# A change to a kernel

A Trainium2 kernel in raw Bass. Each change is traced through the code before it is run; then its result is given, and at the end why.

## The inputs

From the reference program:

~~~python
D_MODEL = 2048
BATCH = 1
SEQ = 256
DEPTH = 2
CHUNK = 64
N_LEFT_CHUNKS = 8
BAND = (N_LEFT_CHUNKS + 1) * CHUNK
A_HEADS = 16
A_HEAD_DIM = 64
A_WIDTH = A_HEADS * A_HEAD_DIM
MAX_REL = 128
N_REL = 2 * MAX_REL + 1
S5_WIDTH = D_MODEL // 2
S5_GROUP = 16
S5_GROUPS = S5_WIDTH // S5_GROUP
S5_STATE = 64
DT_MIN = 0.001
DT_MAX = 0.1
C_HEADS = 16
C_HEAD_DIM = 128
C_WIDTH = C_HEADS * C_HEAD_DIM
Q_BLOCK = 128
EVEN_MIX = A_WIDTH + S5_WIDTH
W_IN_EVEN = 3 * A_WIDTH + S5_WIDTH + A_WIDTH + S5_WIDTH
W_IN_ODD = 3 * C_WIDTH + C_WIDTH + C_HEADS
N_EVEN = (DEPTH + 1) // 2
N_ODD = DEPTH // 2
EPS = 1e-6
N_EVEN_2 = (DEPTH + 1) // 2
N_ODD_2 = DEPTH // 2
NORM_EPS = 1e-6
NEG_INF = -1e30
FORCE_SCORE = 1e30
TINY = 1e-30
D_A = D_MODEL
A_DK = 128
A_HEADS_2 = D_A // 128
A_DV = D_A // A_HEADS_2
A_QK = A_HEADS_2 * A_DK
A_CHUNK = 64
D_B = D_MODEL
B_HEADS = 16
B_DH = D_B // B_HEADS
B_KV = 4
B_HPG = B_HEADS // B_KV
B_KVW = B_KV * B_DH
CMP_LEN = 32
CMP_STRIDE = 16
SEL_LEN = 64
def setup_inputs(seed=0):
    out = dict(first_inputs(seed))
    for name, value in second_inputs(seed + 1).items():
        if name != "x":
            out[name + "_2"] = value
    return out
def setup_inputs(seed=0):
    import zlib
    import numpy as np
    out = dict(_drawn_inputs(seed))
    spreads = {}
    factors = {'norm_even_g': 3.808,
     's5_lambda_re': 64.0,
     's5_lambda_im': 33.88,
     's5_log_dt': 34.128,
     's5_b_re': 47.48,
     's5_b_im': 48.336,
     's5_c_re': 47.368,
     's5_c_im': 48.808,
     'w_glu': 3.265,
     'b_glu': 33.26,
     'norm_odd_g': 8.0}
    for name, (base, spread) in spreads.items():
        noise = np.random.default_rng([zlib.crc32(name.encode()), seed]).standard_normal(out[name].shape)
        drawn = base * np.exp(spread * noise) if base else spread * noise
        out[name] = __import__('jax').numpy.asarray(drawn.astype(out[name].dtype))
    for name, factor in factors.items():
        out[name] = (out[name] * factor).astype(out[name].dtype)
    return out
~~~

## The kernel

This version passes the check below. Parts that the changes do not touch are left out, as marked.

~~~python
from contextlib import ExitStack
import math
import numpy as np
import concourse.bass as bass
from concourse import mybir
F32 = mybir.dt.float32
U32 = mybir.dt.uint32
ALU = mybir.AluOpType
ACT = mybir.ActivationFunctionType
AX_X = mybir.AxisListType.X
P = 128
T = 256
D = 2048
# ... lines 14 to 18 left out
SLOT = TILES * P
HALF_SLOT = SLOT // 2
CREDIT = 12
PAIRS = 8
HEADS = 16
TWO_HEADS = HEADS // 2
GROUPS = 4
HPG = 4
NCMP = 15
N_BLOCKS = GROUPS * NCMP
EARLY_TILES = 7
FIRST_LATE = 18
CMP_LEN, CMP_STRIDE = 32, 16
RGB = 10
# ... lines 33 to 71 left out
class Steps:
    def __init__(self, eng, sem):
        self.eng, self.sem = eng, sem
        self.base, self.n, self.i, self.per = 0, 0, 0, 0
# ... lines 76 to 79 left out
    def settle(self):
        self.eng.wait_ge(self.sem, self.base + self.i * self.per + self.n)
    def enter(self, i, per):
        self.base, self.n, self.i, self.per = self.base + self.n, 0, i, per
    def leave(self, times):
        assert self.n == self.per, f"{self.sem}: {self.n} steps per turn, not {self.per}"
        self.base, self.n, self.i, self.per = self.base + times * self.per, 0, 0, 0
# ... lines 87 to 92 left out
class Fast:
    def __init__(self, ph, pairs, kh, first, one_set=False):
        self.ph, self.pairs, self.kh, self.first, self.one_set = ph, pairs, kh, first, one_set
    def number(self, i, q):
        return self.first + len(self.pairs) * i + q
# ... lines 98 to 104 left out
        ph.base = units
# ... lines 106 to 127 left out
def program(nc, a, out):
    with ExitStack() as ctx:
        def sb(name, shape, dt=F32):
            return ctx.enter_context(nc.sbuf_tensor(name, shape, dt))
        def signal(name):
            s = ctx.enter_context(nc.semaphore(name))
            signals.append(s)
            return s
# ... lines 136 to 144 left out
        def pcol(name, a0=0, width=None):
            c, w = PARAMS[name]
            return par[:, c + a0:c + a0 + (w - a0 if width is None else width)]
# ... lines 148 to 170 left out
        wide_a = sb("wide_a", [P, 8, T])
        wide_b = sb("wide_b", [P, 8, T])
        wide_c = sb("wide_c", [P, 8, T])
# ... lines 174 to 203 left out
        cmp_in = Phase(1, 28, [Load((5, 6, 0, 1, 2, 4, 6, 5)[n], tiles("w_cmp_in", n), SLOT, 7 * (n // 2) + 6 + n % 2)
# ... lines 205 to 207 left out
        nsa = Phase(GROUPS, 42, [Load(n % 4, tiles("w_nsa", n), SLOT, 7 * (n // 2) + 6 + n % 2) for n in range(12)],
# ... lines 209 to 215 left out
        phases = plan([even1, glu, out1, forget, odd1, out2, hgrn, gates, cmp_in, cmp_w1, nsa, out3,
                       rg, out4])
        cmp_w1.loads[0].free0 = cmp_in.base + 1
        fast1, fast2 = Fast(out1, pairs4, 8, 0), Fast(out2, pairs4, 8, 40)
        fast_h = Fast(hgrn, pairs4, 8, 48, True)
        fast_nsa = Fast(nsa, tuple((2 * n, 2 * n + 1, None) for n in range(6)), 8, 48 + 2 * HEADS + GROUPS, True)
        fast_c = Fast(cmp_in, tuple((2 * n, 2 * n + 1, None) for n in range(4)), 8, 48 + 2 * HEADS, True)
        fast_odd = Fast(odd1, tuple((2 * n, 2 * n + 1, None) for n in range(4)), 8, 8, True)
        fast3, fast_rg = Fast(out3, pairs4, 8, 72 + 2 * HEADS + GROUPS), Fast(rg, pairs4, 8, 88 + 2 * HEADS + GROUPS)
        fast4 = Fast(out4, ((0, 1, 2), (3, 4, 5)), 10, 88 + 2 * HEADS + 2 * RGB + GROUPS)
        mix_flat = mix[:, :, :].rearrange("p k t -> p (k t)")
        wides = [w[:, :, :].rearrange("p k t -> p (k t)") for w in (wide_a, wide_b, wide_c)]
# ... lines 228 to 248 left out
        fast_c.spare, fast_c.spare_slots = [wides[2][:, 0:HALF_SLOT], wides[2][:, HALF_SLOT:SLOT],
                                            wides[0][:, 0:HALF_SLOT]], (3, 3, 3)
        compressed_in = wide_b[:, :, :].rearrange("p (b g) t -> p g b t", g=GROUPS)
# ... lines 252 to 290 left out
        wide_b_flat = wide_b[:, :, :].rearrange("p k t -> p (k t)")
# ... lines 292 to 298 left out
        used = ctx.enter_context(nc.semaphore("used"))
# ... lines 300 to 304 left out
        def done(ph, i, unit):
            return ph.base + i * ph.units + unit
# ... lines 307 to 323 left out
        sums_made, forms_made = signal("sums_made"), signal("forms_made")
        first_read, later_read = signal("first_read"), signal("later_read")
# ... lines 326 to 352 left out
        span_ready, decay_ready, w_low, w_high = (signal(n) for n in (
            "span_ready", "decay_ready", "w_low", "w_high"))
        span_low, decay_low = signal("span_low"), signal("decay_low")
        block_made, value_block_made, first_pair_form, last_form_made = (signal(n) for n in (
            "block_made", "value_block_made", "first_pair_form", "last_form_made"))
        near_made, near_picked, near_summed = (signal(n) for n in ("near_made", "near_picked", "near_summed"))
        blocks_made, att_far, att_ready = (signal(n) for n in ("blocks_made", "att_far", "att_ready"))
# ... lines 360 to 366 stand in the diff
        xc_ready, rg_gated, rg_e, rg_log, rg_r, rg_a, rg_v, rg_s, rgg_tanh, rgg_used, rg_mixed = (
            signal(n) for n in ("xc_ready", "rg_gated", "rg_e", "rg_log", "rg_r", "rg_a", "rg_v", "rg_s", "rgg_tanh",
                                "rgg_used", "rg_mixed"))
        sp_in, sp_exp = signal("sp_in"), signal("sp_exp")
        s5 = sb("s5", [P, 4, 36])
        c_in = sb("c_in", [P, 2, P])
        c_tmp = sb("c_tmp", [P, 4, P])
# ... lines 374 to 379 left out
        fl = wide_a[0:16, 0:4, :]
# ... lines 381 to 384 left out
        Kc = sb("Kc", [P, GROUPS * NCMP])
        Vc = sb("Vc", [16, GROUPS, P])
        vc_cur = sb("vc_cur", [P, P])
        near_c = sb("near_c", [P, 2, NCMP])
        score_c = sb("score_c", [P, 2, NCMP])
        prob_c = sb("prob_c", [P, 2, NCMP])
        probT_c = sb("probT_c", [P, T])
        stat = sb("stat", [P, 4, 2, 3])
        xpad = score[:, :, 0:T + 4]
        apart_sem = ctx.enter_context(nc.semaphore("apart"))
        def apart(eng):
            eng.sem_inc(apart_sem, 1)
        step_sem = {n: ctx.enter_context(nc.semaphore(f"{n}_step")) for n in ("dve", "pool", "act")}
# ... lines 398 to 403 stand in the diff
            dv = wide_a[:, lv, :].rearrange("p (n c m) -> p n c m", c=2, m=m)
            ref = bv[:, :, 0, m - 1:m].to_broadcast([P, P // m, m])
            yield eng.tensor_tensor(dv[:, :, 0, :], ref, bv[:, :, 0, :], ALU.subtract)
            yield eng.tensor_tensor(dv[:, :, 1, :], bv[:, :, 1, :], ref, ALU.subtract)
        @block.sync
        def _(sp):
            def fill(ph, ld, i, first):
# ... lines 411 to 424 left out
                else:
                    back, unit = ld.free_later
                    sp.wait_ge(used, ph.base + (i + back) * ph.units + unit)
# ... lines 428 to 452 left out
        def _(pe):
# ... lines 454 to 492 left out
            def block_products(f, i, q, act, sums, sums_needed, late=None, banks_free=(), hooks=(), begun=0,
                               tokens_out=False, last_form=None):
                ph, kh = f.ph, f.kh
                g = f.number(i, q)
                first, second, third = (bank[f.bank(q) + n][:, 0:P] for n in range(3))
                early, later = slice(0, P), slice(P, T)
# ... lines 499 to 516 left out
                pe.wait_ge(first_read, after(2 * g))
# ... lines 518 to 521 left out
                pe.wait_ge(forms_made, after(2 * g + 1))
                pe.wait_ge(sums_made, after(sums_needed - 2 if late is None else late[3]))
                pe.wait_ge(later_read, after(5 * g - 1))
                run(2, second, form(0), lambda j: sums[1][:, j], True, 0, upto)
                pe.wait_ge(later_read, after(5 * g))
                third_upto = kh if late is None else late[4]
                run(3, third, form(1), lambda j: sums[0][:, j], True, 0, third_upto)
                if late is not None:
# ... lines 530 to 540 left out
                    run(3, third, form(1), lambda j: sums[0][:, j], True, third_upto)
                pe.wait_ge(sums_made, after(sums_needed - 1))
                pe.wait_ge(later_read, after(5 * g + 1))
                run(4, second, block(2), lambda j: sums[2][:, j], False)
                pe.wait_ge(first_read, after(2 * g + 1))
                run(5, first, block(1), lambda j: act(1, j, early), False)
                pe.wait_ge(forms_made, after(2 * g + 2))
                if last_form is not None:
                    pe.wait_ge(*last_form)
                pe.wait_ge(later_read, after(5 * g + 2))
                run(6, second, form(2), lambda j: act(1, j, later), False)
                pe.wait_ge(sums_made, after(sums_needed))
                pe.wait_ge(later_read, after(5 * g + 3))
                run(7, third, block(3), lambda j: sums[3][:, j], False)
# ... lines 555 to 674 left out
            def two_heads(i, first):
                s_base = 2 * PAIRS
                def scores():
                    k_pair = fast_odd.number(i, 1)
                    pe.wait_ge(first_read, after(2 * k_pair + 2))
                    pe.wait_ge(later_read, after(5 * k_pair + 5))
# ... lines 681 to 685 left out
                def mix_values():
                    v_pair = fast_odd.number(i, 2)
                    pe.wait_ge(o_used, after(PAIRS + i))
                    pe.wait_ge(first_read, after(2 * v_pair + 2))
                    pe.wait_ge(later_read, after(5 * v_pair + 5))
# ... lines 691 to 715 left out
            def near_levels(j):
# ... lines 717 to 719 left out
                for lv in range(NEAR):
                    keys, queries = (kk, qs) if lv == NEAR - 1 else (wide_b[:, lv, :], wide_b[:, lv, :])
                    for b in range(2):
                        for r in range(4):
                            tokens = slice(b * P + r * TB, b * P + (r + 1) * TB)
# ... lines 725 to 728 left out
            def wide_levels(j):
                pe.wait_ge(att_ready, after(j))
                for b in range(2):
                    for r in range(2):
                        keys = slice(b * P + r * TB, b * P + (r + 1) * TB)
                        pe.matmul(bank[6][r * TB:(r + 1) * TB, (2 * b) * TB:(2 * b + 2) * TB], wide_b[:, 6, keys],
                                  wide_b[:, 6, b * P + 2 * TB:(b + 1) * P], start=True, stop=True)
                    for r in (0, 2):
                        keys = slice(b * P + r * TB, b * P + (r + 1) * TB)
                        mm = pe.matmul(bank[6][r * TB:(r + 1) * TB, (4 + b) * TB:(5 + b) * TB], wide_b[:, 5, keys],
                                       wide_b[:, 5, keys.stop:keys.stop + TB], start=True, stop=True)
                mm.then_inc(blocks_made, 1)
            def far_keys(j):
                pe.wait_ge(h_mixed, after(j - 1))
                pe.matmul(bank[4][:, 0:P], wide_b[:, 7, 0:P], wide_b[:, 7, P:T], start=True, stop=True)\
                    .then_inc(att_far, 1)
            def attend(j):
                v_pair = fast_h.number(j, 1)
                pe.wait_ge(att_ready, after(j + 1))
                pe.wait_ge(first_read, after(2 * v_pair + 2))
                pe.wait_ge(later_read, after(5 * v_pair + 5))
# ... lines 750 to 767 left out
            def head(i, first, second=False):
                f_pair = fast_h.number(i, 0)
                if first:
# ... lines 771 to 778 left out
                    pe.wait_ge(first_read, after(2 * f_pair + 2))
                    values(hgrn, 0, 2, bank[0])
                    pe.wait_ge(later_read, after(5 * f_pair + 5))
# ... lines 782 to 803 left out
            mm.then_inc(gates_made, 1)
            turn_output(last - 1)
            attend(last)
            for q in range(GROUPS):
                block_products(fast_c, 0, q, of_h, sums_h, 48, None, (),
                               ((6, lambda: turn_output(last, False)),) if q == 0 else ())
            wait_load(pe, nsa, 0, 0)
            pe.wait_ge(first_read, after(2 * fast_nsa.first))
# ... lines 812 to 817 stand in the diff
                    if l % TILES == 0:
                        wait_load(pe, cmp_w1, 0, load)
                    blk = (wide_a, wide_c)[n].rearrange("p k t -> p (k t)")
                    mm = pe.matmul(bank[3][64 * n:64 * n + N_BLOCKS, 0:P], blk[:, l * N_BLOCKS:(l + 1) * N_BLOCKS],
                                   tile(cmp_w1, load, l % TILES), start=l == 0, stop=l == CMP_LEN - 1)
                    if l == CMP_LEN - 1:
                        mm.then_inc(used, 1)
                if l == TILES - 1:
                    mm.then_inc(used, 2)
            def turn_hidden():
                for n in range(2):
                    rows = slice(64 * n, 64 * n + N_BLOCKS)
                    pe.wait_ge(c_hidden, after(n + 1))
                    pe.transpose(bank[(7, 5)[n]][:, 0:N_BLOCKS], w3[rows, 0, 0:P], ident[rows, rows])\
                        .then_inc(c_turned, 1)
            def compress_out():
# ... lines 834 to 836 left out
                pe.matmul(bank[4][:, 0:GROUPS * NCMP], at(9, 0, P), w2[:, 0, 0:GROUPS * NCMP], start=True, stop=True)\
                    .then_inc(c_out, 1)
                pe.wait_ge(c_silu, after(2))
                for g in range(GROUPS):
                    mm = pe.matmul(bank[5][0:NCMP, g * P:(g + 1) * P], w2[:, 1, g * NCMP:(g + 1) * NCMP],
# ... lines 842 to 845 left out
            def all_read(i, q):
                g = fast_nsa.number(i, q)
                pe.wait_ge(first_read, after(2 * g + 2))
                pe.wait_ge(later_read, after(5 * g + 5))
            def scores(i, e):
# ... lines 851 to 854 left out
                pe.matmul(bank[3][:, 0:NCMP + P], low, keys_flat[:, 0:NCMP + P], start=True, stop=True)
                pe.matmul(bank[3][:, NCMP + P:NCMP + 384], high, keys_two[:, 0, :], start=True, stop=True)
                pe.matmul(bank[4][:, 0:P], low, keys_two[:, 1, 0:P], start=True, stop=True)
                pe.matmul(bank[4][:, P:384 + NCMP], high, keys_flat[:, NCMP + T:], start=True, stop=True)\
                    .then_inc(s_ready, 1)
            def turn(i, e):
# ... lines 861 to 863 left out
                for tt in range(2):
                    mm = pe.transpose(bank[5 + tt][0:NCMP, 384:512], prob_c[:, tt, :], ident)
# ... lines 866 to 888 left out
            for i in range(GROUPS):
                group(i, i == 0)
            act = of_mix(range(8), range(8, 16))
            block_products(fast3, 0, 0, act, sums3a, 56, None, (),
                           ((3, lambda: turn(GROUPS - 1, 3)), (5, lambda: mix_values(GROUPS - 1, 3))))
# ... lines 894 to 931 left out
        def _(s):
# ... lines 933 to 949 left out
            def first_reads(f, i, q, dst, added=None, between=None):
                n_pair = f.number(i, q)
                s.wait_ge(used, done(f.ph, i, 7 * q + 1))
                s.wait_ge(later_read, after(5 * n_pair - 1))
                s.activation(kept, bank[f.bank(q)][:, 0:P], ACT.Copy).then_inc(first_read, 1)
                if between is not None:
                    between()
                s.wait_ge(used, done(f.ph, i, 7 * q + 5))
                if added is not None:
                    s.wait_ge(x_added, after(added))
                s.activation(dst[:, 0, 0:P], bank[f.bank(q)][:, 0:P], ACT.Copy).then_inc(first_read, 1)
            def block_reads(f, turns, first, x_before, tail=None, g=None, x_raw=None, scaled=None,
# ... lines 962 to 971 left out
                def turn(n, final, between=None):
                    i = first + n
                    for q in range(2):
                        added = x_before + 2 * i + q
                        first_reads(f, i, q, block_pair, added, None if q else between)
                        if tail is None:
                            continue
                        if final and q:
                            for c in range(2):
                                if c:
# ... lines 982 to 984 left out
                                    s.wait_ge(x_added, after(added + 1))
# ... lines 986 to 995 left out
                        s.wait_ge(x_added, after(added + 1))
# ... lines 997 to 1014 left out
            s.activation(s5t[:, 0, :], pcol("log_dt"), ACT.Exp).then_inc(s5_act, 1)
# ... lines 1016 to 1030 left out
            with s.Fori(0, PAIRS) as i:
                s.wait_ge(used, done(even1, i, 1))
# ... lines 1033 to 1035 left out
                s.wait_ge(used, done(even1, i, 2))
# ... lines 1037 to 1044 left out
                s.wait_ge(used, done(even1, i, 3))
                s.activation(kT[:, :], bank[0][:, 0:T], ACT.Copy).then_inc(k_ready, 1)
                s.wait_ge(used, done(even1, i, 4))
# ... lines 1048 to 1052 left out
                s.wait_ge(used, done(even1, i, 5))
# ... lines 1054 to 1057 left out
                s.wait_ge(used, done(even1, i, 6))
# ... lines 1059 to 1061 left out
            for b in range(8):
                s.wait_ge(used, done(glu, 0, b + 1))
# ... lines 1064 to 1072 left out
            def two_heads(i, first):
# ... lines 1074 to 1082 left out
                s.wait_ge(used, done(odd1, i, 22))
                s.wait_ge(later_read, after(5 * z_pair - 1))
                s.activation(kept, bank[0][:, 0:P], ACT.Copy).then_inc(first_read, 1)
# ... lines 1086 to 1088 left out
                s.wait_ge(used, done(odd1, i, 26))
                s.activation(z_two[:, 0, 0:P], bank[0][:, 0:P], ACT.Copy).then_inc(first_read, 1)
                s.wait_ge(first_read, after(2 * z_pair + 2))
                s.wait_ge(later_read, after(5 * z_pair + 5))
# ... lines 1093 to 1099 left out
            def gate_of(j):
                g_pair = fast_h.number(j, 1)
                s.wait_ge(first_read, after(2 * g_pair + 2))
                s.wait_ge(later_read, after(5 * g_pair + 5))
# ... lines 1104 to 1140 left out
            def query_gate(i):
                s.wait_ge(later_read, after(5 * fast_h.number(i, 0) + 5))
# ... lines 1143 to 1153 left out
            def decays_high(i):
                s.wait_ge(span_ready, after(12 * i + 12))
                s.activation(wide_b[:, 4:8, :], wide_a[:, 4:8, :], ACT.Exp).then_inc(decay_ready, 1)
            def first_head():
# ... lines 1158 to 1161 left out
                s.wait_ge(used, done(hgrn, 0, 8))
                s.activation(value_gate[:, 0, :], bank[0][:, 0:T], ACT.Copy).then_inc(first_read, 2)
                decays_low(0)
                s.wait_ge(used, done(hgrn, 0, 14))
                s.activation(value_gate[:, 1, :], bank[1][:, 0:T], ACT.Copy).then_inc(later_read, 5)
# ... lines 1167 to 1203 left out
            s.wait_ge(gates_made, after(1))
# ... lines 1205 to 1209 left out
            for n in range(2):
                rows = slice(64 * n, 64 * n + N_BLOCKS)
                s.wait_ge(used, done(cmp_w1, 0, 3 + n))
                s.activation(w3[rows, 0, 0:P], bank[3][rows, 0:P], ACT.Copy).then_inc(c_hidden, 1)
            for n in range(2):
                s.wait_ge(c_turned, after(n + 1))
                s.activation(w3[:, 1, n * P:n * P + N_BLOCKS], bank[(7, 5)[n]][:, 0:N_BLOCKS], ACT.Tanh, scale=0.5)\
                    .then_inc(c_tanh, 1)
            s_base, g_base = 2 * PAIRS + HEADS, TWO_HEADS
            def keep_turned(i, e):
                s.wait_ge(pt_ready, after(s_base + 4 * i + e + 1))
                for tt in range(2):
                    s.activation(probT_c[0:NCMP, tt * P:(tt + 1) * P], bank[5 + tt][0:NCMP, 384:512], ACT.Copy)
# ... lines 1223 to 1233 left out
            def gates_of(i, q, heads):
                g = fast_nsa.number(i, q)
                s.wait_ge(first_read, after(2 * g + 2))
                s.wait_ge(later_read, after(5 * g + 5))
# ... lines 1238 to 1240 left out
            def keep_compressed():
                s.wait_ge(c_out, after(1))
                s.activation(Kc[:, :], bank[4][:, 0:GROUPS * NCMP], ACT.Copy).then_inc(c_kept, 1)
                s.wait_ge(c_out, after(2))
                s.activation(Vc[0:NCMP, :, :], bank[5][0:NCMP, :].rearrange("p (g d) -> p g d", g=GROUPS), ACT.Copy)\
# ... lines 1246 to 1261 left out
            with s.Fori(1, GROUPS) as i:
                group(i, False)
            block_reads(fast3, 4, 0, 16, between=lambda: keep_turned(GROUPS - 1, 3))
            block_reads(fast3, 4, 4, 16, 2, pcol("g_odd2"), raw_last)
# ... lines 1266 to 1269 left out
            def rg_block(i, first):
                def of(c, name):
                    return cur[:, 8 * c + RG_COLS[name]:8 * c + RG_COLS[name] + 1]
                x_pair, z_pair = fast_rg.number(i, 0), fast_rg.number(i, 1)
                st.enter(0 if first else i - 1, 1)
                if not first:
                    first_reads(fast_rg, i, 0, xpad[:, :, 4:T + 4], None, lambda: root(i - 1))
                    s.wait_ge(used, done(rg, i, 8))
                    s.wait_ge(later_read, after(5 * z_pair - 1))
                    s.activation(kept, bank[3][:, 0:P], ACT.Copy).then_inc(first_read, 1)
# ... lines 1280 to 1288 left out
                if not first:
                    s.wait_ge(used, done(rg, i, 12))
                    s.activation(z_rg[:, 0, 0:P], bank[3][:, 0:P], ACT.Copy).then_inc(first_read, 1)
# ... lines 1292 to 1298 left out
                s.wait_ge(first_read, after(2 * z_pair + 2))
                s.wait_ge(later_read, after(5 * z_pair + 5))
# ... lines 1301 to 1306 left out
            block_reads(fast4, 4, 0, 32, 3, pcol("g_final2"), h)
            norm(4)
        @block.gpsimd
        def _(g):
# ... lines 1311 to 1325 left out
            g.dma_start(cum_two, rows[0:1].to_broadcast([P, 2, T])).then_inc(cum_in, 16)
# ... lines 1327 to 1335 left out
            with g.Fori(0, TWO_HEADS - 1) as i:
                masks(i)
                g.wait_ge(ck_ready, after(4 * i + 4))
                g.dma_start(cum_two, rows[ds(i + 1, 1)].to_broadcast([P, 2, T])).then_inc(cum_in, 16)
            masks(TWO_HEADS - 1)
            def high_spans(i):
# ... lines 1342 to 1348 left out
                dv = wide_a[:, LEVELS - 1, :].rearrange("p (n c m) -> p n c m", c=2, m=CHUNK)
                last = bv[:, :, 0, CHUNK - 1:CHUNK].to_broadcast([P, 2, CHUNK])
                g.tensor_tensor(dv[:, :, 0, :], last, bv[:, :, 0, :], ALU.subtract).then_inc(span_ready, 1)
                g.tensor_copy(dv[:, :, 1, :], bv[:, :, 1, :]).then_inc(span_ready, 1)
                far = wide_a[:, LEVELS, :]
                c64 = [slice(CHUNK * n, CHUNK * (n + 1)) for n in range(4)]
# ... lines 1355 to 1362 left out
            def high_decays(i):
                kk, qs = w9[:, 0, :], w9[:, 1, :]
                g.wait_ge(decay_ready, after(i + 1))
                g.wait_ge(hq_used, after(i + 1))
                for lv in range(4, LEVELS + 1):
                    m = 1 << lv
                    for c, src in ((0, kk), (1, qs)):
                        dv = wide_b[:, lv, :].rearrange("p (n c m) -> p n c m", c=2, m=m)[:, :, c, :]
                        sv = src.rearrange("p (n c m) -> p n c m", c=2, m=m)[:, :, c, :]
                        g.tensor_tensor(dv, dv, sv, ALU.mult).then_inc(w_high, 1)
# ... lines 1373 to 1378 stand in the diff
            st.mark(g.memset(vc_cur[:, :], 0.0))
            st.mark(g.memset(probT_c[:, :], 0.0))
            st.settle()
            with g.Fori(0, GROUPS) as i:
                st.enter(i, 1)
                g.wait_ge(near_ready, after(3 * HPG * i))
                st.mark(g.tensor_copy(slope[:, :], ccol("slopes")[:, ds(HPG * i, HPG)]))
                g.wait_ge(o_ready, after(o_base + 4 * i))
                for c in (0, NCMP + 2 * T):
                    g.tensor_copy(keys_flat[:, c:c + NCMP], Kc[:, ds(NCMP * i, NCMP)]).then_inc(cur_kv, 1)
                g.tensor_copy(vc_cur[0:NCMP, :], Vc[0:NCMP, ds(i, 1), :].rearrange("p a d -> p (a d)"))\
# ... lines 1390 to 1400 left out
                st.leave(GROUPS)
        @block.vector
        def _(v):
# ... lines 1404 to 1425 left out
            def scale(x_raw, first=None):
                for k, n in ((0, 1), (1, 1), (2, 2), (4, 2), (6, 2), (8, 4), (12, 4)):
                    v.tensor_tensor(h[:, k:k + n, :], x_raw[:, k:k + n, :],
                                    rstd[:, :].unsqueeze(1).to_broadcast([P, n, T]), ALU.mult).then_inc(h_ready, n)
                    if k == 6 and first is not None:
                        v.wait_ge(used, done(first, 0, 1))
                        v.tensor_tensor(bank[0][:, 0:T], bank[0][:, 0:T], rstd[:, :], ALU.mult)\
                            .then_inc(first_scaled, 1)
            def sums(dst, lo, hi, before, only=range(4)):
                at_ = lambda x, n: x[:, :, n * P:(n + 1) * P]
                for n in only:
                    if n == 0:
                        ins = v.tensor_tensor(dst[0], at_(lo, 1), at_(hi, 1), ALU.add)
                    elif n == 1:
                        v.wait_ge(sums_made, after(before + 1))
                        ins = v.tensor_tensor(dst[1], dst[0], at_(lo, 0), ALU.subtract)
                    elif n == 2:
                        ins = v.tensor_tensor(dst[2], at_(lo, 1), at_(lo, 0), ALU.subtract)
                    else:
                        v.wait_ge(sums_made, after(before + 2))
                        ins = v.tensor_tensor(dst[3], at_(hi, 0), dst[1], ALU.subtract)
                    ins.then_inc(sums_made, 1)
            def three_forms(f, i, q, first=False):
# ... lines 1449 to 1451 left out
                if not first:
                    v.wait_ge(used, done(f.ph, i, 7 * q - 4))
# ... lines 1454 to 1460 left out
                for n, ((b11, b21, b12, b22), (t2, t1, t4)) in enumerate(pieces(f, q)):
                    ins = v.tensor_tensor(t2, b22, t1, ALU.subtract)
                    if n == len(pieces(f, q)) - 1:
                        ins.then_inc(forms_made, 1)
                    else:
                        st.mark(ins)
            def fourth_form(f, i, q, first=False):
                g = f.number(i, q)
                v.wait_ge(forms_made, after(2 * g + 1))
                if len(pieces(f, q)) > 1:
                    st.settle()
                if not first:
                    v.wait_ge(used, done(f.ph, i, 7 * q - 1))
# ... lines 1474 to 1476 left out
                for n, ((b11, b21, b12, b22), (t2, t1, t4)) in enumerate(pieces(f, q)):
                    ins = v.tensor_tensor(t4, b21, t2, ALU.subtract)
                    if n == len(pieces(f, q)) - 1:
                        ins.then_inc(forms_made, 1)
                    else:
                        st.mark(ins)
            def first_sum(f, i, q):
                g = f.number(i, q)
                v.wait_ge(used, done(f.ph, i, 7 * q + 2))
                v.wait_ge(first_read, after(2 * g + 1))
                v.wait_ge(later_read, after(5 * g))
                v.tensor_tensor(part_b, bank[f.bank(q) + 1][:, 0:P], kept, ALU.add).then_inc(later_read, 1)
            def two_sums(f, i, q, dst):
                g = f.number(i, q)
                second, third = (bank[f.bank(q) + n][:, 0:P] for n in (1, 2))
                v.wait_ge(used, done(f.ph, i, 7 * q + 4))
                v.tensor_tensor(part_c, second, kept, ALU.add).then_inc(later_read, 1)
                v.wait_ge(later_read, after(5 * g + 2))
                v.tensor_tensor(dst[:, 1, P:T], third, part_c, ALU.add).then_inc(later_read, 1)
# ... lines 1496 to 1498 left out
            def fourth_sum(f, i, q, dst):
                v.wait_ge(used, done(f.ph, i, 7 * q + 6))
                v.tensor_tensor(dst[:, 0, P:T], bank[f.bank(q) + 1][:, 0:P], kept, ALU.add).then_inc(later_read, 1)
            def fifth_sum(f, i, q, dst):
                v.wait_ge(used, done(f.ph, i, 7 * q + 7))
                v.tensor_tensor(dst[:, 1, 0:P], bank[f.bank(q) + 2][:, 0:P], part_b, ALU.add).then_inc(later_read, 1)
            def combine(f, i, q, more, block, tail, between=None, scaled=False, final=False, early=None):
                g = f.number(i, q)
# ... lines 1507 to 1526 left out
                if final:
                    v.wait_ge(first_read, after(2 * g + 2))
                    v.wait_ge(later_read, after(5 * g + 4))
# ... lines 1530 to 1536 left out
                    v.wait_ge(later_read, after(5 * g + 5))
# ... lines 1538 to 1545 left out
                v.wait_ge(first_read, after(2 * g + 2))
                v.wait_ge(later_read, after(5 * g + 5))
# ... lines 1548 to 1591 left out
            v.tensor_tensor(g_both[:, :], pcol("g_final"), pcol("g_even2"), ALU.mult).then_inc(g_made, 1)
# ... lines 1593 to 1595 left out
            v.tensor_tensor(lbt[:, 0, :], pcol("lb"), pcol("lb"), ALU.subtract).then_inc(sp_in, 1)
# ... lines 1597 to 1628 left out
            for k in range(KT):
                if k % 4 == 0:
                    v.wait_ge(x_in[k // 4], 16)
                v.tensor_scalar(raw[:, k, :], x[:, k, :], pcol("g_even", k, 1), None, ALU.mult).then_inc(raw_ready, 1)
# ... lines 1633 to 1746 left out
            for b in range(8):
# ... lines 1748 to 1754 left out
                if b % 4 == 3:
                    v.wait_ge(used, glu.base)
# ... lines 1757 to 1763 left out
            v.wait_ge(used, done(forget, 0, 1))
# ... lines 1765 to 1767 left out
            v.sem_inc(forms_made, 2)
            three_forms(fast_odd, 0, 1)
            for e in range(2):
                v.wait_ge(used, done(odd1, 0, 6 + e))
                copied = v.tensor_tensor(q_two[:, e, :], bank[3 + e][:, 0:T], rstd[:, :], ALU.mult)
                copied.then_inc(later_read if e else first_read, 5 if e else 2)
# ... lines 1774 to 1780 left out
            def two_heads(i, first, last):
                base = 2 * PAIRS + 2 * i
# ... lines 1783 to 1795 left out
                for e in range(2):
                    v.wait_ge(s_ready, after(base + e + 1))
# ... lines 1798 to 1804 left out
                for e in range(2):
                    v.wait_ge(e_ready, after(base + e + 1))
# ... lines 1807 to 1840 left out
            def from_raw(ph, unit, dst, src, sem, times):
                v.wait_ge(used, done(ph, 0, unit))
                v.tensor_tensor(dst, src[:, 0:T], rstd[:, :], ALU.mult).then_inc(sem, times)
            def forget_in(i, raw=False):
                f_pair = fast_h.number(i, 0)
                v.wait_ge(first_read, after(2 * f_pair + 2))
                if not raw:
                    v.wait_ge(later_read, after(5 * f_pair + 4))
# ... lines 1849 to 1875 left out
            def low_decays(i):
                st.settle()
                v.wait_ge(hq_used, after(i + 1))
                for lv in range(4):
# ... lines 1880 to 1882 left out
                    for c, src in ((0, kk), (1, qs)):
                        dv = wide_b[:, lv, :].rearrange("p (n c m) -> p n c m", c=2, m=m)[:, :, c, :]
# ... lines 1885 to 1890 left out
            def pick_levels(j):
# ... lines 1892 to 1894 left out
                mask = ccol("level").bitcast(U32).rearrange("p (l t) -> p l t", l=NEAR).unsqueeze(2)\
                    .to_broadcast([P, NEAR, 2, TB])
# ... lines 1897 to 1908 left out
            def output_norm(j):
# ... lines 1910 to 1918 left out
                for tt in range(2):
                    cols = slice(tt * P, (tt + 1) * P)
# ... lines 1921 to 1923 left out
            def two_forms(i, q, first=False):
# ... lines 1925 to 1928 left out
                else:
                    v.wait_ge(used, done(hgrn, i, 7 * q - 4))
# ... lines 1931 to 1933 left out
                v.tensor_tensor(t2, b22, t1, ALU.subtract).then_inc(forms_made, 2)
# ... lines 1935 to 1937 left out
            def last_form(i):
                v.wait_ge(used, done(hgrn, i, 6))
                (b11, b21, b12, b22), (t2, t1, t4) = pieces(fast_h, 1)[0]
                v.tensor_tensor(t4, b21, t2, ALU.subtract).then_inc(last_form_made, 1)
            def value_block(i):
                (b11, b21, b12, b22), _ = pieces(fast_h, 1)[0]
                v.wait_ge(forms_made, after(2 * fast_h.number(i, 1) + 2))
                v.tensor_tensor(b12, b12, b22, ALU.subtract).then_inc(value_block_made, 1)
            def first_pair_last(i):
                v.wait_ge(forms_made, after(2 * fast_h.number(i, 0) + 2))
                v.wait_ge(used, done(hgrn, i, -1))
# ... lines 1949 to 1984 left out
            v.sem_inc(forms_made, 4)
            from_raw(hgrn, 1, fq[:, 0, :], bank[0], first_read, 2)
# ... lines 1987 to 1991 left out
            from_raw(hgrn, 7, fq[:, 1, :], bank[1], later_read, 5)
# ... lines 1993 to 2006 left out
            (b11, b21, b12, b22), (t2, t1, t4) = pieces(fast_c, 0)[0]
            for n in range(2):
                v.wait_ge(landed[cmp_in.loads[n].slot], cmp_in.loads[n].land0)
            v.wait_ge(used, done(hgrn, HEADS - 1, 10))
            st.mark(v.tensor_tensor(t1, b12, b11, ALU.subtract))
            pick_levels(HEADS - 1)
            st.mark(v.tensor_tensor(b12, b12, b22, ALU.subtract))
            st.settle()
            v.tensor_tensor(t2, b22, t1, ALU.subtract).then_inc(forms_made, 1)
            v.wait_ge(decay_ready, after(HEADS))
# ... lines 2017 to 2031 stand in the diff
                                                   ALU.mult))
            most, all_lengths = slice(0, GROUPS - 1), slice(0, CMP_LEN)
            for q in range(GROUPS):
                pair = fast_c.number(0, q)
                if q:
                    first_sum(fast_c, 0, q)
                if q == 1:
                    v.wait_ge(final_guess, after(1))
                    refine(sq[:, 0, :], ssq[:, :], sq[:, 1, :])
                    final_scale(0, 3)
# ... lines 2042 to 2065 stand in the diff
                v.wait_ge(landed[nsa.loads[n].slot], nsa.loads[n].land0)
                v.wait_ge(used, nsa.scratch_free[5])
            then(v.tensor_tensor(t1, b12, b11, ALU.subtract))
            v.tensor_tensor(t2, b22, t1, ALU.subtract).then_inc(forms_made, 1)
            then(v.tensor_tensor(b12, b12, b22, ALU.subtract))
            v.wait_ge(used, done(cmp_w1, 0, 2))
            sums(sums_nsa, h[:, 0:8, :], h[:, 8:16, :], 48, range(2, 4))
            v.wait_ge(gate_exp, after(1))
# ... lines 2074 to 2076 left out
            def hidden():
                for n in range(2):
                    v.wait_ge(c_tanh, after(n + 1))
                    then(v.scalar_tensor_tensor(w4[:, n, 0:N_BLOCKS], w3[:, 1, n * P:n * P + N_BLOCKS], 1.0,
                                                bank[(7, 5)[n]][:, 0:N_BLOCKS], ALU.add, ALU.mult))
                    v.tensor_scalar(w2[:, n, 0:N_BLOCKS], w4[:, n, 0:N_BLOCKS], 0.5, None, ALU.mult).then_inc(c_silu, 1)
# ... lines 2083 to 2087 left out
            def head_max(i, e):
# ... lines 2089 to 2092 left out
                for tt in range(2):
                    st.mark(v.tensor_tensor_reduce(score_c[:, tt, :], bank[3 + tt][:, (0, 384)[tt]:(0, 384)[tt] + NCMP],
                                                   near_c[:, tt, :], 1.0, -3e38, ALU.add, ALU.max,
                                                   stat[:, 0, tt, 0:1]))
                for b in range(2):
                    for tt, (cols, mask) in enumerate(((slice(0, P), near_low), (slice(P, 384), near_high[:, :]))):
                        at_ = slice(cols.start + (NCMP, 0)[b], cols.stop + (NCMP, 0)[b])
                        st.mark(v.tensor_tensor_reduce(score[:, b, cols], bank[3 + b][:, at_], mask, 1.0, -3e38,
# ... lines 2101 to 2103 left out
            def head_probs(i, e):
# ... lines 2105 to 2107 left out
                for tt in range(2):
                    st.mark(v.scalar_tensor_tensor(prob_c[:, tt, :], prob_c[:, tt, :], stat[:, 3, tt, 0:1],
                                                   ccol("seen_c", tt * NCMP, NCMP), ALU.mult, ALU.mult))
# ... lines 2111 to 2123 left out
            def nsa_group(i, first, last):
# ... lines 2125 to 2151 left out
                if first:
                    v.wait_ge(used, nsa.base)
# ... lines 2154 to 2163 left out
            with v.Fori(1, GROUPS - 1) as i:
                st.enter(i - 1, 57)
                nsa_group(i, False, False)
                st.leave(GROUPS - 2)
            nsa_group(GROUPS - 1, False, True)
            def late_sums(q):
                if q == 0:
                    v.wait_ge(used, out3.base)
                    v.wait_ge(o_used, after(o_base + HEADS))
                sums(sums3b, mix[:, 16:24, :], mix[:, 24:32, :], 56, range(2 * q, 2 * q + 2))
            add_out(fast3, 4, 0, None, True, late_sums, False, lambda: head_out(GROUPS - 1, 3))
# ... lines 2175 to 2178 left out
            def constants(i):
                then(v.tensor_copy(cur[:, 0:16], pcol("rg")[:, ds(16 * i, 16)]))
            def convolve(i):
                x_pair = fast_rg.number(i, 0)
                v.wait_ge(first_read, after(2 * x_pair + 2))
                v.wait_ge(later_read, after(5 * x_pair + 5))
# ... lines 2185 to 2225 left out
            v.sem_inc(forms_made, 4)
            from_raw(rg, 1, x_rg[:, 0, :], bank[0], first_read, 2)
            from_raw(rg, 7, x_rg[:, 1, :], bank[1], later_read, 5)
# ... lines 2229 to 2304 left out
def lay_out(i):
# ... lines 2306 to 2353 left out
    def blocks(w):
        return series(w, [[4 * P * turn + P * n for n in range(4)] for turn in range(4)])
    halves = i["odd_w_out_2"][0].reshape(RGB, 2, P, D).transpose(1, 0, 2, 3)
    most, rest = (halves[:, s].reshape(-1, D) for s in (slice(0, 8), slice(8, RGB)))
# ... lines 2358 to 2397 left out
~~~

## The check

Each version is built for the chip and then run in the instruction-level simulator with its race detector on. The run must end, and the outputs must be finite and agree with the reference within bounds. A version can fail by a data race, a semaphore race, a deadlock, NaN or inf, wrong values, a read of memory that it has not written, or a refusal by the build. The simulator fills memory that was never written with NaN and refuses most reads of bytes that still belong to an earlier tile.

## Change 1, to the kernel above

~~~diff
--- before.py
+++ after.py
@@ -360,7 +360,7 @@
         ho_ready, ho_guess, ho_norm, ht_ready, h_mixed = (signal(n) for n in (
             "ho_ready", "ho_guess", "ho_norm", "ht_ready", "h_mixed"))
         gate_exp = signal("gate_exp")
-        gates_made = signal("gates_made")
+        gates_made, values_windowed = signal("gates_made"), signal("values_windowed")
         cblk_ready, c_tanh, c_silu, c_out, c_kept, c_hidden, c_turned = (signal(n) for n in (
             "cblk_ready", "c_tanh", "c_silu", "c_out", "c_kept", "c_hidden", "c_turned"))
         nkv_ready, near_ready, cur_kv = signal("nkv_ready"), signal("near_ready"), signal("cur_kv")
@@ -398,6 +398,15 @@
         block = ctx.enter_context(nc.Block())
         def after(n):
             return n + CREDIT
+        def blocks(eng, n, lengths, groups):
+            at_, steps = lengths.start, lengths.stop - lengths.start
+            g0, gs = groups.start, groups.stop - groups.start
+            base = wide_b[:, 4 * n + g0, at_:at_ + 1]
+            windows = bass.AP(base.tensor, base.offset, [base.ap[0], [1, steps], [T, gs], [CMP_STRIDE, NCMP]])
+            dst = (wide_a, wide_c)[n][:, :, :].rearrange("p k t -> p (k t)")[:, 0:CMP_LEN * N_BLOCKS]\
+                .rearrange("p (l g n) -> p l g n", l=CMP_LEN, g=GROUPS)[:, lengths, groups]
+            added = pcol(("pe_k", "pe_v")[n])[:, lengths].unsqueeze(2).unsqueeze(3)
+            return eng.tensor_tensor(dst, windows, added.to_broadcast([P, steps, gs, NCMP]), ALU.add)
         def spans(eng, lv):
             m = 1 << lv
             bv = w5[:, 1, :].rearrange("p (n c m) -> p n c m", c=2, m=m)
@@ -812,6 +821,7 @@
             for j in range(EARLY_TILES):
                 pe.matmul(bank[0][:, 0:P], weights(fast_nsa, 0, 0, j), of_h(0, j, slice(0, P)), start=j == 0, stop=False)
             pe.wait_ge(cblk_ready, after(2))
+            pe.wait_ge(values_windowed, after(1))
             for l in range(CMP_LEN):
                 for n in range(2):
                     load = 2 * (l // TILES) + n
@@ -1373,6 +1383,11 @@
             with g.Fori(0, HEADS) as i:
                 high_spans(i)
                 high_decays(i)
+            third = fast_c.number(0, GROUPS - 2)
+            g.wait_ge(first_read, after(2 * third + 2))
+            g.wait_ge(later_read, after(5 * third + 5))
+            g.wait_ge(used, done(cmp_in, 0, 24))
+            blocks(g, 1, slice(0, CMP_LEN), slice(0, GROUPS - 1)).then_inc(values_windowed, 1)
             g.wait_ge(c_kept, after(2))
             g.wait_ge(ho_ready, after(HEADS))
             o_base, s_base = PAIRS + TWO_HEADS, 2 * PAIRS + HEADS
@@ -2017,15 +2032,6 @@
             fourth_form(fast_c, 0, 0)
             first_sum(fast_c, 0, 0)
             output_norm(HEADS - 1)
-            def blocks(n, lengths, groups):
-                at_, steps = lengths.start, lengths.stop - lengths.start
-                g0, gs = groups.start, groups.stop - groups.start
-                base = wide_b[:, 4 * n + g0, at_:at_ + 1]
-                windows = bass.AP(base.tensor, base.offset, [base.ap[0], [1, steps], [T, gs], [CMP_STRIDE, NCMP]])
-                dst = (wide_a, wide_c)[n][:, :, :].rearrange("p k t -> p (k t)")[:, 0:CMP_LEN * N_BLOCKS]\
-                    .rearrange("p (l g n) -> p l g n", l=CMP_LEN, g=GROUPS)[:, lengths, groups]
-                added = pcol(("pe_k", "pe_v")[n])[:, lengths].unsqueeze(2).unsqueeze(3)
-                return v.tensor_tensor(dst, windows, added.to_broadcast([P, steps, gs, NCMP]), ALU.add)
             def final_scale(k0, k1):
                 for k in range(k0, k1):
                     st.mark(v.scalar_tensor_tensor(x[:, k, :], x[:, k, :], pcol("g_final", k, 1), sq[:, 0, :], ALU.mult,
@@ -2042,24 +2048,22 @@
                 elif q == 2:
                     final_scale(3, 10)
                 elif q == 3:
-                    blocks(0, slice(FIRST_LATE, CMP_LEN), most)
+                    blocks(v, 0, slice(FIRST_LATE, CMP_LEN), most)
                 two_sums(fast_c, 0, q, compressed_in[:, q])
                 if q < GROUPS - 1:
                     three_forms(fast_c, 0, q + 1)
-                else:
-                    blocks(1, all_lengths, most)
                 fourth_sum(fast_c, 0, q, compressed_in[:, q])
                 if q < GROUPS - 1:
                     fifth_sum(fast_c, 0, q, compressed_in[:, q])
                     fourth_form(fast_c, 0, q + 1)
-            blocks(0, slice(0, FIRST_LATE), most)
+            blocks(v, 0, slice(0, FIRST_LATE), most)
             last_pair = fast_c.number(0, GROUPS - 1)
             v.wait_ge(first_read, after(2 * last_pair + 2))
             v.wait_ge(later_read, after(5 * last_pair + 4))
-            blocks(0, all_lengths, slice(GROUPS - 1, GROUPS)).then_inc(cblk_ready, 1)
+            blocks(v, 0, all_lengths, slice(GROUPS - 1, GROUPS)).then_inc(cblk_ready, 1)
             fifth_sum(fast_c, 0, GROUPS - 1, compressed_in[:, GROUPS - 1])
             v.wait_ge(later_read, after(5 * last_pair + 5))
-            blocks(1, all_lengths, slice(GROUPS - 1, GROUPS)).then_inc(cblk_ready, 1)
+            blocks(v, 1, all_lengths, slice(GROUPS - 1, GROUPS)).then_inc(cblk_ready, 1)
             sums(sums_nsa, h[:, 0:8, :], h[:, 8:16, :], 48, range(2))
             (b11, b21, b12, b22), (t2, t1, t4) = pieces(fast_nsa, 0)[0]
             for n in range(2):
~~~

### Trace

1. The hunks in order.
   - Signal hunk: adds the semaphore `values_windowed`.
   - Helper hunk: `blocks` moves to program level and takes `eng`. It reads `wide_b` and the `pe_k`/`pe_v` columns, and writes `wide_a` or `wide_c`.
   - PE hunk: adds `pe.wait_ge(values_windowed, after(1))` before the `cmp_w1` products.
   - GpSimd hunk: three waits, then the value windows of groups 0 to 2, with an increment.
   - Vector hunks: the local helper goes, `v` is passed, and `blocks(1, all_lengths, most)` under `q == 3` is removed.

2. Operand shapes. For n=1 and groups 0:3, `base` is `wide_b[:, 4, 0:1]`. The window is `[1,32],[256,3],[16,15]`. Its last element within a row is 31 + 14*16 = 255, inside T. The rows are 4, 5 and 6. The destination is columns 0 to 1919 of `wide_c`, stepped 60 per length and 15 per group, with three free dimensions. `added` broadcasts to `[P,32,3,15]`. All operands are F32 in SBUF. GpSimd may run `tensor_tensor` there and no PSUM is touched, so the operands are legal.

3. Who writes rows 4, 5 and 6 before the GpSimd read? `compressed_in[:, q][:, 1]` is row 4+q. `two_sums` writes its P:T half and `fifth_sum` its 0:P half. `fast_c.first` is 48+32 = 80, so `third` = 82. GpSimd waits `first_read >= after(166)` and `later_read >= after(415)`. The fifth later read of pair 82 is `fifth_sum(fast_c, 0, 2, ...)`, which raises it to exactly 5*82+5 = 415. Pairs 80 and 81 are lower in the same count. The reads see complete data.

4. Does the write hit live scratch? `fast_c.spare` names `wides[2][:, 0:HALF_SLOT]`, `wides[2][:, HALF_SLOT:SLOT]` and the start of `wides[0]`. The PE reads `form(0)` in run 2, `form(1)` in run 3 and `form(2)` in run 6. `three_forms` reuses its destinations after unit 7q-4, the previous pair's unit 3. `fourth_form` waits for 7q-1, its unit 6. For q=3, runs 2 and 3 are units 23 and 24.
   If the spares follow the `(t2, t1, t4)` order, the two in `wide_c` are free at `done(cmp_in, 0, 24)`, the value waited for, and the third lies in `wide_a`. The passing order agrees: the low lengths of `wide_a` are written only after `fourth_sum`, which waits for unit 27. The body of `pieces` is left out. Nothing printed contradicts this wait.

5. Do the two engines overlap in `wide_c`? Vector's remaining call covers group 3, offsets 45 to 59 in each run of 60. GpSimd covers 0 to 44. The elements are disjoint.

6. Can the PE read too early? The PE needs `cblk_ready >= after(2)` and `values_windowed >= after(1)`. The latter is incremented once, on the writing instruction, so its completion gates the PE. The three groups from GpSimd and the fourth from Vector are both covered. The Trainium skill's "GPSIMD Engine Reference" says that completion requires all eight cores' writes to have landed.

7. Could it deadlock? GpSimd leaves its HEADS loop and waits for pair 82 reads and unit 24 of `cmp_in`. Vector and Scalar make the reads without waiting for this new increment. The PE reaches unit 24 in `block_products(fast_c, 0, 3, ...)` before its new wait. GpSimd's following wait is `c_kept`, which comes after `cmp_w1` and so after the increment. There is no cycle.

8. Semaphore form. `signal` appends the new name to `signals`, and `after(1)` is 13 like its neighbours. There is one incrementer and one waiter. The line that applies the credit is left out. GpSimd's waits are on monotone counts, and later pairs only raise them.

9. Which order did the removed Vector call supply? Formerly Vector was the only reader of value rows 4 to 7, so its own later waits, on increments issued behind the window reads, separated those reads from its next writes there. Now rows 4 to 6 are read by GpSimd. A Vector write to `wide_b` needs an ordering on that read. The earliest such ordering on Vector is `v.wait_ge(used, done(cmp_w1, 0, 2))`, because the PE passes `values_windowed` before unit 2 of `cmp_w1`. Any write after that wait is ordered.

10. What does Vector write before that wait? It writes `sums(sums_nsa, ..., 48, range(2))` directly after the last `blocks(v, 1, ...)`, then `t1`, `t2` and `b12` of `fast_nsa`. The latter wait for `landed` and `nsa.scratch_free[5]`. The first two sums have no buffer wait at all; `dst[1]` waits only for its own `sums_made`. Each sum holds 8*128 = 1024 columns, so the two hold 2048, exactly one `wide_b`. The definition of `sums_nsa` is in lines left out, near the printed `wide_b_flat = wide_b[...]`.

11. Does the use fit? `wide_a` and `wide_c` are still read by the PE throughout `cmp_w1`. `h` is the source. `mix` rows 16 to 31 are consumed as outputs by `sums3b` later. Sums 2 and 3 wait for `cmp_w1` unit 2, the release at `l == TILES - 1`, which frees weight slots and not the wide buffers. The first two sit just behind the last reads of `wide_b`, as if that buffer had just become free. The placement is consistent with `wide_b_flat`, though no printed line proves it.

12. If it holds, follow the race. The second sum, columns 1024 to 2047, would cover rows 4 to 7. Vector reaches it after `later_read` count 5*83+5 and its own blocks. GpSimd may still be in its 1440-element read of rows 4 to 6, or not have started it. No Vector wait names `values_windowed`, and unit 28 of the PE does not depend on it. A read by one engine and a write by another would then be unordered.

13. Names and neighbours. `most` and `all_lengths` are still defined on Vector and still used. `blocks` in `lay_out` is a separate scope. The GpSimd neighbour before is `high_decays`, which writes `wide_b` rows 4 upward; those writes are long past through `w_high` and the last `attend`. The neighbours after are the memsets of `vc_cur` and `probT_c`, other buffers.

14. Weighing. Producer waits, PE wait, operands and absence of a cycle all close on printed lines. The open place is reuse of `wide_b` by the first two `sums_nsa` writes, which lost the order from Vector's own waits that protected rows 4 to 6. The forecast is a data race between GpSimd's window read and Vector's `sums` write. It rests on an unprinted allocation, so a pass remains quite possible.

Verdict before the run: it fails with a data race (chance of passing: 46 in 100).

### Result

The version failed with a data race.

~~~text
RaceCondition: Single-core race (core 0)
WRITE(wide_c) without proper synchronization with prior op READ(wide_c) which is DVE instruction #2332, but this WRITE is only synchronized with DVE instructions through #2331.
Prior Instruction I-11281 : DVE TensorTensor wait:S[used]>=637 out=[dt.float32@wide_a_set:[[2048, 128], [1, 1024]]] in=[dt.float32@ring_set+13312:[[14336, 128], [1, 1024]], dt.float32@wide_c_set:[[2048, 128], [1, 1024]]] op=AluOpType.subtract  update:S[forms_made]++1
Current Instruction I-8895 :  PL TensorTensor wait:S[used]>=641 out=[dt.float32@wide_c_set:[[2048, 128], [60, 32], [1, 45]]] in=[dt.float32@wide_b_set+1024:[[2048, 128], [1, 32], [256, 3], [16, 15]], dt.float32@par_set+273:[[465, 128], [1, 32], [0, 3], [0, 15]]] op=AluOpType.add  update:S[values_windowed]++1
~~~

## Trying a fix

The current instruction is GpSimd's value-window write of `wide_c`, waiting for `used` 641. The prior one, with `used` 637, is `fourth_form(fast_c, 0, 3)`: it reads `t2` at the start of `wide_c` and writes `t4` into `wide_a`. The two waits differ by four, matching units 24 and 20. The PE's unit 24 needs only `forms_made` 2*83+1; the fourth form brings 2*83+2, which the PE first awaits before run 6. The removed Vector call came after that read in program order, with the `later_read` wait in `two_sums` of pair 83 between them, which covers it. GpSimd can therefore await `forms_made` of pair 83, the count made by the reading instruction itself. The same lost order concerns `wide_b`, likely holding the first `sums_nsa` outputs: Vector needs `values_windowed` before writing them. Placing that wait before its last value-window call also orders the two `wide_c` writers.

~~~diff
--- before.py
+++ after.py
@@ -1388,4 +1388,5 @@
             g.wait_ge(later_read, after(5 * third + 5))
             g.wait_ge(used, done(cmp_in, 0, 24))
+            g.wait_ge(forms_made, after(2 * fast_c.number(0, GROUPS - 1) + 2))
             blocks(g, 1, slice(0, CMP_LEN), slice(0, GROUPS - 1)).then_inc(values_windowed, 1)
             g.wait_ge(c_kept, after(2))
@@ -2064,4 +2065,5 @@
             fifth_sum(fast_c, 0, GROUPS - 1, compressed_in[:, GROUPS - 1])
             v.wait_ge(later_read, after(5 * last_pair + 5))
+            v.wait_ge(values_windowed, after(1))
             blocks(v, 1, all_lengths, slice(GROUPS - 1, GROUPS)).then_inc(cblk_ready, 1)
             sums(sums_nsa, h[:, 0:8, :], h[:, 8:16, :], 48, range(2))
~~~

The first wait counts the exact read named in the message. The second puts the window reads and writes before Vector's last value windows and both sums. Vector makes `forms_made` 168 before its new wait, and the PE's unit 24 does not depend on that wait, so no cycle appears. The next `forms_made` step follows unit 28, behind the counted increment. A remaining risk is some left-out use of `wide_b` or `wide_c`. Chance of passing: 88 in 100.

The patched version passed the check.

The run confirms that nothing is reported once both waits stand; no run tested either hunk alone, and the patched version was not run on a chip. The `forms_made` wait cures the reported fault. The Vector wait rests on a guess about the left-out `sums_nsa`, and its place adds more order than needed: group 3's value windows share no element with GpSimd's call, so their overlap is given up. Directly before `sums(sums_nsa, ..., range(2))` is another place for it.

## Why change 1 failed

The rule is that engines are ordered only through semaphores; the architecture page of the Trainium skill says so. Before the change the value windows ran on Vector, behind `fourth_form` in its own queue and behind a `later_read` wait that covers it. After it, none of GpSimd's three waits covered that read. A chip is exposed too: t2 could be overwritten while being read, giving a wrong form (not run).

The trace in hindsight. The right class was reached by a wrong cause: steps 9 to 12 chose the `sums_nsa` write against the `wide_b` read.

Step 4 is false: "Nothing printed contradicts this wait." `fourth_form` prints a read of t2, and its count is not among those that unit 24 needs. For the same reason the step's "the two in `wide_c` are free at `done(cmp_in, 0, 24)`" is false: that unit does not cover `fourth_form`'s read of t2. The message confirms the step's guess that t2 lies in `wide_c` and t4 in `wide_a`. Step 5 looked only at Vector's remaining window call and passed over that read. Step 14 is false in "The open place is reuse of `wide_b`"; the t2 read was open as well. Step 2 is slightly off in "columns 0 to 1919": groups 0 to 2 end at column 31*60 + 44 = 1904.

The second fault, named in steps 10 to 12, rested on the unprinted `sums_nsa`. The patched version cannot have it, since `v.wait_ge(values_windowed, after(1))` precedes those sums. Whether it was real stays open: no run had the first wait without the second.

To carry over. When a write moves from one engine to another, list every earlier read and write of those bytes that the old engine's program order together with its waits covered, including reads that derive a further operand, and check that the new engine's waits cover each, directly or through a chain of semaphores; then do the same for what the moved instruction reads and for later accesses to what it reads or writes.
